# A change to a kernel

A Trainium2 kernel in raw Bass. Each change is traced through the code before it is run; then its result is given, and at the end why.

## The inputs

From the reference program:

~~~python
D_MODEL = 1024
BATCH = 1
SEQ = 512
DEPTH = 2
CHUNK = 64
D_HEAD = 64
QBLOCK = 128
ROPE_THETA = 10000.0
EPS = 1e-6
A_HEADS = 4
A_DV = 2 * D_HEAD
B_HEADS = 8
B_LOOKBACK = 8
B_BAND = (B_LOOKBACK + 1) * CHUNK
B_MAX_REL = 256
B_REL_SIZE = CHUNK + B_MAX_REL
C_HEADS = 4
C_DV = 2 * D_HEAD
N_BRANCH = 3
D_FF = 2816
A_QK = A_HEADS * 2 * D_HEAD
A_V = A_HEADS * A_DV
B_QKV = B_HEADS * D_HEAD
C_QK = C_HEADS * D_HEAD
C_V = C_HEADS * C_DV
SPLITS = (A_QK, A_QK, A_V, B_QKV, B_QKV, B_QKV, C_QK, C_QK, C_V, C_V, N_BRANCH * D_MODEL)
IN_COLS = sum(SPLITS)
DEPTH_2 = 1
ATT_HEADS = 8
ATT_HEAD_DIM = 64
ATT_WIDTH = ATT_HEADS * ATT_HEAD_DIM
ATT_PATTERNS = ((128, 1), (512, 4), (2048, 16))
ATT_BLOCK = 128
SSD_HEADS = 8
SSD_HEAD_DIM = 64
SSD_WIDTH = SSD_HEADS * SSD_HEAD_DIM
SSD_GROUPS = 2
SSD_STATE = 128
SSD_CHUNK = 128
SSD_CONV_CH = SSD_WIDTH + 2 * SSD_GROUPS * SSD_STATE
DT_MIN = 0.001
DT_MAX = 0.1
LRU_WIDTH = 512
LRU_BLOCKS = 8
LRU_C = 8.0
CONV_WIDTH = 4
def setup_inputs(seed=0):
    out = dict(first_inputs(seed))
    for name, value in second_inputs(seed + 1).items():
        if name != "x":
            out[name + "_2"] = value
    return out
def setup_inputs(seed=0):
    import zlib
    import numpy as np
    out = dict(_drawn_inputs(seed))
    spreads = {}
    factors = {'ffn1_norm': 3.103,
     'a_q_norm': 4.287,
     'a_k_norm': 4.213,
     'a_lambda_q1': 3.581,
     'a_subln': 9.904,
     'b_q_norm': 8.0,
     'b_k_norm': 8.0,
     'c_out_norm': 5.909,
     'ffn2_norm': 4.622,
     'ssd_conv_b_2': 17.988,
     'ssd_d_2': 37.432,
     'ssd_norm_2': 23.272,
     'lru_ba_2': 200.0,
     'lru_bx_2': 200.0,
     'a_lambda_q2': 3.668,
     'b_rel_bias': 2.902,
     'norm_mix_2': 5.355,
     'ssd_dt_bias_2': 4.889,
     'ssd_a_log_2': 5.742,
     'lru_conv_w_2': 26.016,
     'lru_conv_b_2': 64.0,
     'lru_wa_2': 64.0,
     'lru_wx_2': 41.296,
     'lru_lambda_2': 64.0,
     'norm_ffn_2': 8.0}
    for name, (base, spread) in spreads.items():
        noise = np.random.default_rng([zlib.crc32(name.encode()), seed]).standard_normal(out[name].shape)
        drawn = base * np.exp(spread * noise) if base else spread * noise
        out[name] = __import__('jax').numpy.asarray(drawn.astype(out[name].dtype))
    for name, factor in factors.items():
        out[name] = (out[name] * factor).astype(out[name].dtype)
    return out
~~~

## The kernel

This version passes the check below. Parts that the changes do not touch are left out, as marked.

~~~python
import math
from dataclasses import dataclass, field
import numpy as np
import concourse.bass as bass
from concourse import mybir
from concourse.alu_op_type import AluOpType as ALU
F32 = mybir.dt.float32
F32R = mybir.dt.float32r
ACT = mybir.ActivationFunctionType
P = 128
T = 512
D = 1024
KD = 8
KB = 1024
NEG = -1.0e30
# ... lines 16 to 29 left out
    at, out = 0, {}
# ... lines 31 to 40 left out
VEC, NVEC = vec_layout()
# ... lines 42 to 46 left out
class Steps:
    def __init__(self, nc, name, by=1):
        self.sem, self.by, self.n, self.at, self.counted = nc.alloc_semaphore(name), by, 0, {}, False
    def up(self, *keys):
        self.n += self.by
        for k in keys:
            if self.counted:
                assert self.at[k] == self.n, k
            else:
                assert k not in self.at, k
                self.at[k] = self.n
        return self.sem, self.by
    def sig(self, *keys):
        return self.sem, max(self.at[k] for k in keys) if self.counted else 0
    def total(self):
        return self.sem, max(self.at.values()) if self.counted else 0
# ... lines 63 to 65 left out
    def then_inc(self, sem, by):
        return self
    def wait_ge(self, sem, value):
        return self
# ... lines 70 to 76 left out
        self.engine, self.past = engine, {}
        self.dma_start = engine.dma_start
    def wait_ge(self, sem, value):
        if value > self.past.get(id(sem), 0):
            self.past[id(sem)] = value
            self.engine.wait_ge(sem, value)
# ... lines 83 to 161 left out
    def chunk(self, at, ticks, kt, n, loads, src, pre=(), post=(), gone=(), ext=False):
# ... lines 163 to 165 left out
        before = [self.mix(*x) for x in pre]
# ... lines 167 to 186 left out
    def fill(self, key, at, banks, chunks, need=None):
# ... lines 188 to 216 left out
        cs, at = [], self.now
# ... lines 218 to 221 left out
        banks = [2 * self.side, 2 * self.side + 1, 2 - 2 * self.side, 3 - 2 * self.side]
# ... lines 223 to 248 left out
def plan_ffn(p, st, keep):
    _, _, wd, l, _ = FFN[st]
    at = {}
# ... lines 252 to 258 left out
        at[0, name] = p.now
        p.fill((st, 0, name), p.now, banks, pieces(0, name, 8), need)
    def product(b, name, banks, need=None):
        at[b, name] = p.now
# ... lines 263 to 277 left out
    def down(g, last):
# ... lines 279 to 281 left out
        if last:
            steps = [(kb, m) for kb in range(2) for m in (0, 2, 4)] + [(0, 6), (1, 6)]
            home = {0: (4, 5), 2: (0, 1), 4: (2, 3), 6: (4, 5)}
        else:
            steps = [(kb, q + m) for q in (0, 4) for kb in range(2) for m in (0, 2)]
# ... lines 287 to 316 left out
    at["end"] = p.now
    return at
class Kernel:
    def __init__(self, nc, dram):
        self.nc, self.d = nc, dram
        self.bank = [nc.alloc_psum_tensor(f"bank{i}", [P, T], F32)[:, :] for i in range(8)]
        self.pe, self.act, self.dve = (Steps(nc, f"s_{n}_steps") for n in ("tensor", "scalar", "vector"))
# ... lines 324 to 330 stand in the diff
        for i in range(2):
            self.steps[f"table{i}"] = Steps(nc, f"s_table{i}_landed", 16)
            self.steps[f"swap{i}"] = Steps(nc, f"s_swap{i}_landed", 16)
        self.memory()
        self.layout()
    def sig(self, ref):
        return self.steps[ref[0]].sig(ref[1])
    def sb(self, name, cols, at, dt=F32):
        return self.nc.alloc_sbuf_tensor_at(f"k_{name}", [P, cols], dt, offset=at)[:, :]
    def memory(self):
# ... lines 341 to 349 left out
        hi, lo = sb("xh", 8 * T, xo, F32R), sb("xl", 8 * T, xo + 16 * KB, F32R)
        self.XN = [(tile(hi, i), tile(lo, i)) for i in range(8)]
        at = base + 48 * KB
# ... lines 353 to 357 left out
        self.C = C = sb("const", NCONST, at)
# ... lines 359 to 364 left out
        self.vec = sb("vec", NVEC, ph + 102 * KB)
        self.lamv = sb("lamv", 512, ph + 100 * KB)
# ... lines 367 to 398 left out
        self.XC, self.TAB2 = f("xc2", 4, 82), f("tab2", 2, 90)
# ... lines 400 to 406 stand in the diff
    def x_ready(self, st, k):
        if st == 0:
            return (f"x{k}", "x")
        before = st - 1
# ... lines 411 to 413 left out
        self.at = {}
        p.open_more(-9.0, None)
        for st in range(8):
# ... lines 417 to 424 left out
    def plan_mixer(self, p, st, l):
        at = {"start": p.now}
        out = lambda eng, job: (lambda m: (eng, ("out", st, job, m)))
        turns = lambda job: (lambda m: ("act" if m % 2 == 0 else "dve", ("out", st, job, m)))
        lin = lambda job, c0, n, eng: at.update({job: p.linear((st, job), "w_in", l, 0, KD, c0, n, out(eng, job))})
# ... lines 430 to 433 left out
        for job, c0 in (("bq", 1536), ("bk", 2048)):
# ... lines 435 to 455 left out
        at["end"] = p.now
        return at
    def plan_mixer2(self, p, st):
        at = {"start": p.now}
        turns = lambda job: (lambda m: ("act" if m % 2 == 0 else "dve", ("out", st, job, m)))
        def lin(job, c0, n, eng, name="w_in_2", r0=0, kts=KD):
            at[job] = p.linear((st, job), name, 0, r0, kts, c0, n, lambda m: (eng, ("out", st, job, m)))
        lin("q", 0, 512, "dve")
        lin("k", 512, 512, "act")
        lin("dt", 3072, 128, "dve")
        at["v"] = p.tokens((st, "v"), "w_in_2", 0, 1024, turns("v"))
# ... lines 467 to 479 stand in the diff
    def three(self, e, o, x, c, wh, wl, moving, first, end, ahead, marks):
        xh, xl, kx = x
        a, b = ((wh, wl), (xh, xl)) if moving else ((xh, xl), (wh, wl))
        e.wait_ge(*self.act.sig(("wh", c.i), ("xh",) + kx))
        e.matmul(o, a[0], b[0], start=first, stop=False, skip_group_check=True)
        e.wait_ge(*self.dve.sig(("xl",) + kx))
        if len(ahead) > 1:
            e.wait_ge(*self.sig(ahead[1]))
        if moving:
            e.matmul(o, wh, xl, start=False, stop=False, skip_group_check=True)
# ... lines 490 to 502 left out
    def pe_linear(self, e, groups, x, key):
        t, tile_ = groups[0].at, 0
        for g in groups:
            nt, k0, kts = len(g.banks), 0, sum(c.kt for c in g.chunks)
            for c in g.chunks:
                wh, wl = self.parts(c)
                for m in range(nt):
                    cols = slice(m * P, (m + 1) * P)
                    for k in range(c.kt):
                        yield t
                        t += 1
                        end, last = k0 + k == kts - 1, k == c.kt - 1
# ... lines 515 to 520 left out
    def pe_tokens(self, e, g, x, key):
        t, k0 = g.at, 0
        for c in g.chunks:
            wh, wl = self.parts(c)
            for m in range(4):
                s = slice(m * P, (m + 1) * P)
                for k in range(2):
                    yield t
                    t += 1
                    end = k0 + k == KD - 1
                    xh, xl, kx = x(k0 + k)
# ... lines 532 to 558 left out
    def pe_plain(self, e, st, name, row):
        g = self.p.group[st, 0, name]
        t, w = g.at, BLOCKS[0][1]
        for h, c in enumerate(g.chunks):
            wh, wl = self.parts(c)
            for m in range(4):
                for jj in range(2):
# ... lines 566 to 568 left out
                    end = row == "2" and j == 3
# ... lines 570 to 573 left out
    def pe_down(self, e, st, part, last):
        nf = BLOCKS[2 * part][1] // P
        steps = [(kb, m) for kb in range(2) for m in (0, 2, 4)] + [(0, 6), (1, 6)]
        if not last:
            steps = [(kb, q + m) for q in (0, 4) for kb in range(2) for m in (0, 2)]
        for kb, m0 in steps:
# ... lines 580 to 583 left out
            for m in range(2):
                cols = slice(m * P, (m + 1) * P)
                for k in range(nf):
                    yield t
                    t += 1
                    end, spent = kb == 1 and k == nf - 1, m == 1 and k == nf - 1
# ... lines 590 to 593 left out
    def pe_ffn(self, e, st):
# ... lines 595 to 599 left out
        for b in range(1, NB):
# ... lines 601 to 609 left out
            yield from self.pe_block(e, st, b, "P3", "S4", False)
        yield from self.pe_down(e, st, NB // 2 - 1, True)
    def pe_main(self, e):
        un = lambda st: (lambda k: self.UN[k] + ((st, "u", k),))
        xn = lambda st: (lambda k: self.XN[k] + ((st, "n", k),))
        for st in range(8):
# ... lines 616 to 618 left out
            elif st == 6:
                yield from self.pe_linear(e, at["q"], un(st), (st, "q"))
# ... lines 621 to 627 stand in the diff
                    yield from self.pe_linear(e, at["wo", g], y, (st, "wo", g))
            else:
# ... lines 630 to 649 left out
    def sp_main(self, e):
# ... lines 651 to 653 left out
        for n, (uid, count, free, source) in enumerate(self.p.transfers):
            for k in ahead.get(n, ()):
                e.dma_start(X3[:, k:k + 1, :], x[:, k:k + 1, :]).then_inc(*self.steps[f"x{k}"].up("x"))
# ... lines 657 to 661 left out
            e.dma_start(dst, src).then_inc(*self.steps[f"raw{uid}"].up(count))
        out = self.d["out"].rearrange("(k p) n -> p k n", p=P)
        for k in range(KD):
            e.wait_ge(*self.dve.sig(("y", k)))
            e.dma_start(out[:, k, :], self.X[k]).then_inc(*self.steps["out"].up(k))
        e.wait_ge(*self.steps["out"].here())
# ... lines 668 to 709 left out
        if st not in FFN:
# ... lines 711 to 715 left out
    def act_entry(self, e, st, k):
        s = self.SC[6 + k % 2]
        e.wait_ge(*self.sig(self.x_ready(st, k)))
        if st == 0:
            e.wait_ge(*self.steps["vec"].total())
# ... lines 721 to 772 left out
    def act_ffn_sums(self, e, st, q):
# ... lines 774 to 779 left out
        for name, src, key in (("S3", s, "ss"), ("S2", s, "s2"), ("S1", self.SC[9], "sq_"), ("S4", s, "s4")):
# ... lines 781 to 787 left out
            for i, j in enumerate(two):
                e.activation(self.SX[name][j][0], half(src, i), ACT.Copy).then_inc(*self.act.up(("xh", st, name, j)))
    def dve_ffn_sums(self, e, st, q):
        t = self.ffn_sums_ticks(st, q)
        s, d, qs, two = self.SC[6 + q], self.SC[8], self.SC[9], (2 * q, 2 * q + 1)
        def rests(name, src):
            for i, j in enumerate(two):
                hi, lo = self.SX[name][j]
                e.wait_ge(*self.act.sig(("xh", st, name, j)))
                e.tensor_tensor(lo, half(src, i), hi.bitcast(F32), ALU.subtract).then_inc(*self.dve.up(("xl", st, name, j)))
# ... lines 798 to 805 left out
        for i, j in enumerate(two):
            e.wait_ge(*self.dve.sig(("xl", st, "S3", j)))
# ... lines 808 to 813 left out
        if q:
            e.wait_ge(*self.dve.sig(("xl", st, "S1", 1)))
# ... lines 816 to 821 left out
        for i, j in enumerate(two):
            e.wait_ge(*self.dve.sig(("xl", st, "S1", two[1])))
# ... lines 824 to 840 left out
    def dve_plain(self, e, st):
        for t in range(4):
            yield self.at[st][0, "B22"] + 10.3 + 2 * t
            g = self.p.group[st, 0, "B22"]
            e.wait_ge(*self.pe.sig(("done", st, 0, "B22", t)))
# ... lines 846 to 849 left out
    def turned(self, b):
        if b == 0:
            return [(self.SC[t], ("up", t)) for t in range(4)]
# ... lines 853 to 859 stand in the diff
    def pe_turns(self, e, st, b):
        for q in range(BLOCKS[b][1] // P):
# ... lines 862 to 869 left out
            elif q > 1:
                e.wait_ge(*self.dve.sig(("xl", st, "h") + self.h_key(b, q - 2)))
            elif b:
                nf = BLOCKS[b - 1][1] // P
                back = nf - 2 + q if nf % 2 == 0 else nf - 1 - q
                e.wait_ge(*self.dve.sig(("xl", st, "h") + self.h_key(b - 1, back)))
# ... lines 876 to 879 left out
    def act_turns(self, e, st, b):
        for q in range(BLOCKS[b][1] // P):
# ... lines 882 to 887 left out
            e.activation(self.H[i][0], self.bank[6 + q % 2], ACT.Copy).then_inc(*self.act.up(("xh", st, "h", part, i)))
    def dve_turns(self, e, st, b):
        for q in range(BLOCKS[b][1] // P):
# ... lines 891 to 893 left out
            e.wait_ge(*self.act.sig(("xh", st, "h", part, i)))
            e.tensor_tensor(lo, self.bank[6 + q % 2], hi.bitcast(F32), ALU.subtract).then_inc(*self.dve.up(("xl", st, "h", part, i)))
# ... lines 896 to 898 left out
        w, banks = BLOCKS[b][1], self.p.group[st, b, "P1"].banks
# ... lines 900 to 1017 left out
                e.tensor_tensor(lo, self.SC[7 + (k - 1) % 2], hi.bitcast(F32), ALU.subtract).then_inc(*self.dve.up(("xl", st, "n", k - 1)))
    def qk_tiles(self, st):
        l, at, out = st // 3, self.at[st], []
        sg = 8 * l
        gains = {"aq": self.sm2[:, sg:sg + 1], "ak": self.vc(f"ak_{l}"), "bq": self.sm2[:, sg + 1:sg + 2], "bk": self.vc(f"bk_{l}")}
        for job in ("aq", "ak", "bq", "bk"):
# ... lines 1024 to 1035 left out
        for job, m, i, t, home, bank, gain, sums, s, r, mm_ in self.qk_tiles(st):
# ... lines 1037 to 1048 left out
        for job, m, i, t, home, bank, gain, sums, s, r, mm_ in self.qk_tiles(st):
# ... lines 1050 to 1072 left out
        for job, m, i, t, home, bank, gain, sums, s, r, mm_ in self.qk_tiles(st):
# ... lines 1074 to 1089 left out
        for job in ("cq", "ck"):
# ... lines 1091 to 1094 left out
    def pool_rotate(self, e, st):
        for n, (job, m, i, t, home, s) in enumerate(self.rotations(st)):
# ... lines 1097 to 1105 left out
            for r in range(0, P, 32):
                e.dma_start(s[r:r + 32, :], home[r ^ 32:(r ^ 32) + 32, :]).then_inc(*self.steps[f"swap{i % 2}"].up(("swap", st, job, m, r)))
    def dve_rotate(self, e, st, job, m, i, home, s):
        e.wait_ge(*self.steps[f"swap{i % 2}"].sig(("swap", st, job, m, 96)))
        e.wait_ge(*self.steps["const"].total())
# ... lines 1111 to 1115 left out
        for job, m, i, t, home, s in self.rotations(st):
# ... lines 1117 to 1133 left out
    def attention(self, st, kind):
        at = self.at[st]
        if kind == "a":
            start, end = at["start"] + 82.0, at["phase2"] - 18.0
            ring = lambda i: self.SC[(i // 2) % 4] if i % 2 == 0 else self.SC[4 + (i // 2) % 3]
            q = [(self.QKA[t], self.QKA[4 + t], self.LA[t], self.LA[4 + t]) + self.QKH[t % 2] for t in range(4)]
            ready = [(("dve", ("rot", st, "aq", t)), ("dve", ("rot", st, "ak", t))) for t in range(4)]
            v = lambda h, kt: self.QKA[8 + kt][:, h * P:(h + 1) * P]
            return dict(start=start, step=(end - start) / 37.0, ring=ring, q=q, ready=ready, v=v, dv=P, vjob="av", heads=1,
                        tab=lambda h: (self.TAB[1], ("table1", (st, "mask"))))
        ring = lambda i: self.SC[2 * ((i // 2) % 3) + i % 2]
        if kind == "b":
            start, end = at["phase2"] + 3.0, at["phase3"] - 1.0
            q = [(self.QKB[t], self.QKB[4 + t], self.LB[t], self.LB[4 + t]) + self.QKH[t % 2] for t in range(4)]
            ready = [(("dve", ("qn", st, "bq", t)), ("dve", ("qn", st, "bk", t))) for t in range(4)]
# ... lines 1149 to 1155 stand in the diff
        return dict(start=start, step=(end - start) / 37.0, ring=ring, q=q, ready=ready, v=v, dv=64, vjob="v", heads=2,
                    tab=lambda h: (self.TAB2[h % 2], (f"table{h % 2}", (st, "alibi", h))))
# ... lines 1158 to 1164 stand in the diff
                e.wait_ge(*self.pe.sig(("score", st, kind, 8 * t - 10)))
            elif kind == "b":
                e.wait_ge(*self.pe.sig(("score", st, "a", 30)))
            e.activation(qh, q, ACT.Copy).then_inc(*self.act.up(("qh", st, kind, t)))
            e.activation(kh, k, ACT.Copy).then_inc(*self.act.up(("kh", st, kind, t)))
# ... lines 1170 to 1176 stand in the diff
    def scores(self, e, outs, q, k, qcols, kcols, marks):
        qh, ql = q
        kh, kl = k
        for n, (x, y) in enumerate(((qh, kh), (ql, kh), (qh, kl))):
# ... lines 1181 to 1184 left out
    def pe_attention(self, e, st, kind):
        a = self.attention(st, kind)
# ... lines 1187 to 1326 left out
            e.tensor_tensor(y[t][1], self.bank[7], y[t][0].bitcast(F32), ALU.subtract).then_inc(*self.dve.up(("xl", st, "y", i, t), ("pair", st, kind, t)))
# ... lines 1328 to 1377 left out
        e.tensor_tensor(y[1], r, y[0].bitcast(F32), ALU.subtract).then_inc(*self.dve.up(("xl", st, "y", i, m)))
# ... lines 1379 to 1405 left out
        at = (0, 4 * P, 7 * P, 9 * P)
# ... lines 1407 to 1438 left out
        at = (0, 4 * P, 7 * P, 9 * P)
# ... lines 1440 to 1479 left out
                        e.tensor_tensor(self.MLO[k], dst, self.MHI[k].bitcast(F32), ALU.subtract).then_inc(*self.dve.up(("xl", st, "merged", k)))
# ... lines 1481 to 1488 left out
        for job in ("cq", "ck"):
# ... lines 1490 to 1521 left out
    def pool_tables(self, e, st):
        yield self.at[st]["start"] + 64.5
        e.wait_ge(*self.pe.sig(("done", st, "ak", 3)))
        e.dma_start(self.TAB[1], self.d["maskA"]).then_inc(*self.steps["table1"].up((st, "mask")))
        a = self.attention(st, "b")
        for h in range(8):
# ... lines 1528 to 1533 left out
            e.dma_start(self.TAB[s], self.d["relT"][st // 3, h]).then_inc(*self.steps[f"table{s}"].up((st, "rel", h)))
        r = self.retention_ticks(st)
        for h in range(4):
# ... lines 1537 to 1539 left out
            e.dma_start(self.TAB[s], self.d["decay"][h]).then_inc(*self.steps[f"table{s}"].up((st, "decay", h)))
    def m2_drains(self, st, job, n=1):
        at = self.at[st][job]
# ... lines 1543 to 1562 left out
    def dve_m2_xc(self, e, st):
        for j in range(2):
            for m, t, bank in self.m2_drains(st, ("xc", j)):
                yield t + 0.4
                e.wait_ge(*self.pe.sig(("done", st, ("xc", j), m)))
                self.conv_taps(e, bank, self.XC[2 * j + m], "lcw", "lcb", 2 * j + m, 4, [("out", st, ("xc", j), m)])
    def act_m2_gelu(self, e, st):
        for j in range(2):
            for m, t, bank in self.m2_drains(st, ("gelu", j)):
                yield self.at[st]["gelu", j][0].at + 16.4 + 0.1 * m
                e.wait_ge(*self.pe.sig(("done", st, ("gelu", j), m)))
                self.table(e, "gelu", False)
                e.activation(self.GE[2 * j + m], bank, ACT.Gelu_apprx_tanh).then_inc(*self.act.up(("out", st, ("gelu", j), m)))
# ... lines 1576 to 1587 left out
    def dve_m2_xbc(self, e, st):
        for m, t, bank in self.m2_drains(st, "xbc"):
            yield t + 0.4
            e.wait_ge(*self.pe.sig(("done", st, "xbc", m)))
            self.conv_taps(e, bank, self.CV[m], "cw", "cb", m, 8, [("out", st, "xbc", m)])
    def act_m2_xbc(self, e, st):
        for m, t, bank in self.m2_drains(st, "xbc"):
            yield t + 4.5
            e.wait_ge(*self.dve.sig(("out", st, "xbc", m)))
# ... lines 1597 to 1605 stand in the diff
            yield t + 5.0 * i
            e.wait_ge(*self.dve.sig(("out", st, ("xc", q), 1)))
            e.wait_ge(*self.steps["wb"].total())
# ... lines 1609 to 1615 stand in the diff
    def lru_tiles(self, m):
        i = m % 2
        return self.SC[6 + 2 * i], self.SC[7 + 2 * i], (self.AV[2 * m] if m < 2 else (self.ACC, self.R)[i])
    def act_lru(self, e, st, q):
        t, banks = self.lru_ticks(st, q), self.lru_banks(st, q)
        two = (2 * q, 2 * q + 1)
        sp, nsp = self.sm3[:, 296:300], self.sm3[:, 300:304]
        for i, m in enumerate(two):
# ... lines 1624 to 1626 left out
            if q:
                e.wait_ge(*self.dve.sig(("xl", st, "y", 1, m - 2)))
# ... lines 1629 to 1649 left out
        for m in two:
            r, g, a = self.lru_tiles(m)
            yield t + 20.0 + 3 * (m % 2)
            e.wait_ge(*self.dve.sig(("lru", st, m)))
            y = self.Y2[self.y2(1, m)]
            if m == 3:
                e.wait_ge(*self.pe.sig(("score", st, "m2", 30)))
            e.activation(y[0], r, ACT.Copy).then_inc(*self.act.up(("xh", st, "y", 1, m)))
    def dve_lru(self, e, st, q):
# ... lines 1659 to 1673 left out
        for m in two:
# ... lines 1675 to 1681 left out
            e.wait_ge(*self.act.sig(("out", st, ("gelu", m // 2), m % 2)))
            e.tensor_tensor(r, r, self.GE[m], ALU.mult).then_inc(*self.dve.up(("lru", st, m)))
            yield t + 21.0 + 3 * (m % 2)
            y = self.Y2[self.y2(1, m)]
            e.wait_ge(*self.act.sig(("xh", st, "y", 1, m)))
            e.tensor_tensor(y[1], r, y[0].bitcast(F32), ALU.subtract).then_inc(*self.dve.up(("xl", st, "y", 1, m)))
# ... lines 1688 to 1730 left out
    def dve_steps(self, e, st):
# ... lines 1732 to 1742 left out
        e.tensor_tensor(b3(s["dt"]), b3(b[:, 0:32]), bc8(self.vec[:, c:c + 8]), ALU.add).then_inc(*self.dve.up(("dtb", st)))
# ... lines 1744 to 1757 left out
    def act_steps(self, e, st):
# ... lines 1759 to 1763 left out
        e.activation(self.sm3[:, 256:264], self.vec[:, c:c + 8], ACT.Exp).then_inc(*self.act.up(("av", st)))
        yield t + 27.0
        e.wait_ge(*self.dve.sig(("decraw", st)))
        if self.loaded not in ("natural_log_exp_and_others", "exp_and_others"):
            self.table(e, "exp_and_others")
        e.activation(s["dec"], s["dec"], ACT.Exp).then_inc(*self.act.up(("dec", st)))
        e.activation(self.sm3[:, 264:296], s["tot"], ACT.Exp).then_inc(*self.act.up(("cdec", st)))
    def ssd_ticks(self, st):
        x = self.at[st]["xbc"]
        t = done_tick(x[1], 1)
        u = done_tick(x[3], 1)
        out = {("xdt", c): t + 8.0 + 3 * c for c in range(4)}
# ... lines 1776 to 1782 stand in the diff
    def pe_ssd_setup(self, e, st):
        t = self.ssd_ticks(st)
        for c in range(4):
            yield t["xdt", c]
            b = self.bank[4 + c]
            e.wait_ge(*self.act.sig(("ct", st, 3)))
            e.wait_ge(*self.sig((("dve", ("max", st, "m2", 30)), ("dve", ("max", st, "m2", 31)), ("act", ("pt", st, "m2", 31)),
                                 ("dve", ("pair", st, "m2", 3)))[c]))
# ... lines 1791 to 1793 left out
        for g in range(2):
            yield t["bc", g]
            e.wait_ge(*self.act.sig(("ct", st, 6 + g)))
            e.wait_ge(*self.dve.sig(("xdt", st, 2 * g + 1)))
# ... lines 1798 to 1804 left out
    def pe_ssd_state(self, e, st):
        t = self.ssd_ticks(st)
        for c in range(3):
            yield t["state", c]
            e.wait_ge(*self.dve.sig(("xdc", st, c)))
# ... lines 1810 to 1824 left out
    def dve_ssd_setup(self, e, st):
        t, s = self.ssd_ticks(st), self.ssd_steps()
        r3 = lambda a: a.rearrange("p (h n) -> p h n", h=8)
        for c in range(4):
            yield t["xdt", c] + 0.8
            e.wait_ge(*self.pe.sig(("xT", st, c)))
            e.wait_ge(*self.dve.sig(("dt", st)))
            e.tensor_tensor(r3(self.XDT[c]), r3(self.bank[4 + c]), self.spread(s["dt"], c), ALU.mult).then_inc(*self.dve.up(("xdt", st, c)))
        for c in range(3):
            yield t["state", c] - 1.0
            e.wait_ge(*self.act.sig(("dec", st)))
# ... lines 1836 to 1843 stand in the diff
            if c == 0:
                e.tensor_copy(self.PRV[0], self.bank[7]).then_inc(*self.dve.up(("prev", st, 0)))
# ... lines 1846 to 1848 left out
            e.tensor_tensor(r3(self.PRV[c]), r3(self.PRV[c - 1]), self.spread(self.sm3[:, 264:296], c), ALU.mult).then_inc(*self.dve.up())
            e.wait_ge(*self.dve.here())
            e.tensor_tensor(self.PRV[c], self.PRV[c], self.bank[7], ALU.add).then_inc(*self.dve.up(("prev", st, c)))
# ... lines 1852 to 1854 left out
    def pe_ssd_heads(self, e, st):
        t, s = self.ssd_ticks(st), self.ssd_steps()
        for q in range(4):
            for j in range(2):
                h = 2 * q + j
                yield t["head", q] + 0.5 * j
# ... lines 1861 to 1867 left out
                    i = e.matmul(b[:, c * P:(c + 1) * P], col, self.tri, start=True, stop=True, skip_group_check=True)
                i.then_inc(*self.pe.up(("seg", st, h)))
# ... lines 1870 to 1876 stand in the diff
                e.wait_ge(*self.dve.sig(("lc", st, h)))
                e.wait_ge(*self.dve.sig(("prev", st, 2)))
                for c in range(4):
                    x = slice(c * P, (c + 1) * P)
                    i = e.matmul(o[base:base + 64, x], self.XDT[c][:, h * 64:(h + 1) * 64], L[:, x], start=c == 0, stop=c == 0, skip_group_check=True)
                    if c:
                        i = e.matmul(o[base:base + 64, x], self.PRV[c - 1][:, h * 64:(h + 1) * 64], C[:, x], start=False, stop=True,
                                     skip_group_check=True)
                i.then_inc(*self.pe.up(("y", st, h)))
    def act_ssd_heads(self, e, st):
        t = self.ssd_ticks(st)
        for q in range(4):
            for j in range(2):
# ... lines 1890 to 1892 left out
                e.wait_ge(*self.pe.sig(("seg", st, h)))
# ... lines 1894 to 1902 left out
    def dve_ssd_heads(self, e, st):
        t, s = self.ssd_ticks(st), self.ssd_steps()
        for q in range(4):
            for j in range(2):
# ... lines 1907 to 1910 left out
                e.wait_ge(*self.steps["seg"].total())
                e.wait_ge(*self.dve.sig(("ncs", st)))
                for c in range(4):
                    x = slice(c * P, (c + 1) * P)
                    i = e.scalar_tensor_tensor(out=L[:, x], in0=self.bank[4 + j][:, x], scalar=s["ncs"][:, c * 8 + h:c * 8 + h + 1],
                                               in1=self.SEG[:, x], op0=ALU.add, op1=ALU.add)
                    i.then_inc(*self.dve.up(*([("lmask", st, h)] if c == 3 else [])))
            for j in range(2):
                h = 2 * q + j
                L, C = self.ssd_tiles(h)
                yield t["head", q] + 4.2 + 0.8 * j
                e.wait_ge(*self.act.sig(("ct", st, 6 + h // 4)))
# ... lines 1923 to 1929 stand in the diff
            e.wait_ge(*self.dve.here())
            e.scalar_tensor_tensor(out=x, in0=x, scalar=0.5, in1=self.Z2[q], op0=ALU.mult, op1=ALU.mult).then_inc(*self.dve.up(("yg", st, q)))
    def pe_ssd_norm(self, e, st, g):
        yield self.ssd_ticks(st)["norm", g]
# ... lines 1934 to 1936 left out
    def act_ssd_norm(self, e, st, g):
        t = self.ssd_ticks(st)["norm", g]
        for j in range(2):
# ... lines 1940 to 1948 stand in the diff
        self.table(e, "natural_log_exp_and_others")
        self.act_rstd(e, self.R, self.bank[7], 1.0 / 256, 1, ("srstd", st, g))
        for j in range(2):
            m = 2 * g + j
            yield t + 4.0 + j
            e.wait_ge(*self.dve.sig(("sn", st, m)))
# ... lines 1955 to 1957 left out
            e.activation(y[0], self.CV[m], ACT.Copy).then_inc(*self.act.up(("xh", st, "y", 2, m)))
    def dve_ssd_norm(self, e, st, g):
# ... lines 1960 to 1967 left out
        for j in range(2):
            m = 2 * g + j
            e.scalar_tensor_tensor(out=self.CV[m], in0=self.CV[m], scalar=self.vc("sn", m), in1=self.R, op0=ALU.mult,
                                   op1=ALU.mult).then_inc(*self.dve.up(("sn", st, m)))
        for j in range(2):
# ... lines 1973 to 1975 left out
            e.wait_ge(*self.act.sig(("xh", st, "y", 2, m)))
            e.tensor_tensor(y[1], self.CV[m], y[0].bitcast(F32), ALU.subtract).then_inc(*self.dve.up(("xl", st, "y", 2, m)))
    def dve_m2_out(self, e, st):
        for part in range(3):
            for m in range(KD):
                g = self.at[st]["wo", part][m // 2]
                yield done_tick(g, m % 2) + 0.4
                before = ("dve", ("x", st, part - 1, m)) if part else self.x_ready(st, m)
                self.dve_residual(e, st, part, m, 1.0, ("done", st, "wo", part, m), g.banks[m % 2], before)
# ... lines 1985 to 1987 left out
    def act_m2_out(self, e, st):
        for m in range(KD):
# ... lines 1990 to 2002 stand in the diff
            yield self.at[st]["start"] + 34.0 if t == 0 else a["start"] + (8 * t - 0.4) * a["step"]
# ... lines 2004 to 2012 stand in the diff
        e.memset(self.WB, 0.0).then_inc(*self.dve.up(("wbzero", st)))
    def table(self, e, name, put=True):
# ... lines 2015 to 2023 left out
    def act_start(self, e):
        yield -20.0
        e.dma_start(self.vec, self.d["vpack"]).then_inc(*self.steps["vec"].up("vec"))
# ... lines 2027 to 2029 left out
    def dve_start(self, e):
# ... lines 2031 to 2034 left out
        for k in range(KD):
            yield -8.8 + 2.0 * (k // 2) + 0.1 * k
            if k == 0:
                e.wait_ge(*self.steps["vec"].total())
                e.wait_ge(*self.pe.sig(("warm", 3)))
            self.dve_entry(e, 0, k)
    def pool_start(self, e):
# ... lines 2042 to 2048 stand in the diff
        self.act_softplus(e, self.sm3[:, 296:300], self.sm3[:, 300:304], ("lamexp",))
# ... lines 2050 to 2053 left out
    def dve_params(self, e):
        c = lambda i: self.sm2[:, i:i + 1]
        yield 4.2
        e.wait_ge(*self.steps["vec"].total())
        for i, n in enumerate(("n1_0", "n2_0", "n1_1", "n2_1", "nf2")):
            c0 = VEC[n][0] + 4
            e.tensor_scalar(self.neg[:, 4 * i:4 * i + 4], self.vec[:, c0:c0 + 4], -1.0, None, ALU.mult).then_inc(*self.dve.up())
        lam = VEC["lam"][0]
        e.tensor_scalar(self.sm3[:, 296:300], self.vec[:, lam:lam + 4], -1.0, None, ALU.mult).then_inc(*self.dve.up(("lamneg",)))
# ... lines 2063 to 2067 left out
            e.tensor_scalar(c(o + 2), self.vc(f"sub_{l}"), 1.0 - lam_init, None, ALU.mult).then_inc(*self.dve.up())
        for l in range(2):
# ... lines 2070 to 2076 stand in the diff
                                   c(o + 5)).then_inc(*self.dve.up(("lamdot", l)))
        yield 24.0
# ... lines 2079 to 2112 left out
        for st in FFN:
            s += [self.pe_ffn_norm(e, st)] + [self.pe_turns(e, st, b) for b in range(NB)]
        for st in (1, 4, 6):
            s.append(self.pe_mixer_norm(e, st))
        for st in (1, 4):
            s += [self.pe_qk(e, st), self.pe_attention(e, st, "a"), self.pe_attention(e, st, "b"), self.pe_heads(e, st, "a"),
                  self.pe_retention(e, st), self.pe_heads(e, st, "c")]
        s += [self.pe_attention(e, 6, "m2"), self.pe_steps(e, 6), self.pe_lru(e, 6, 0), self.pe_lru(e, 6, 1), self.pe_ssd_setup(e, 6),
              self.pe_ssd_state(e, 6), self.pe_ssd_heads(e, 6), self.pe_ssd_norm(e, 6, 0), self.pe_ssd_norm(e, 6, 1)]
# ... lines 2122 to 2126 left out
        for st in FFN:
            s += [self.act_ffn_norm(e, st), self.act_ffn_sums(e, st, 0), self.act_ffn_sums(e, st, 1), self.act_plain(e, st),
                  self.act_blocks(e, st), self.act_downs(e, st)] + [self.act_turns(e, st, b) for b in range(NB)]
        for st in (1, 4):
# ... lines 2131 to 2136 left out
              self.act_attention(e, 6, "m2"), self.act_pairs(e, 6, "m2", 0), self.act_steps(e, 6), self.act_m2_gelu(e, 6),
# ... lines 2138 to 2142 left out
        for st in FFN:
            s += [self.dve_ffn_norm(e, st), self.dve_ffn_sums(e, st, 0), self.dve_ffn_sums(e, st, 1), self.dve_plain(e, st),
                  self.dve_blocks(e, st), self.dve_downs(e, st)] + [self.dve_turns(e, st, b) for b in range(NB)]
        for st in (1, 4):
# ... lines 2147 to 2152 left out
              self.dve_halves(e, 6, "m2"), self.dve_attention(e, 6, "m2"), self.dve_pairs(e, 6, "m2", 0), self.dve_steps(e, 6),
# ... lines 2154 to 2159 left out
        for st in (1, 4):
# ... lines 2161 to 2187 left out
def constants():
# ... lines 2189 to 2208 left out
    alibi = np.stack([np.where(ok, -s * r + np.log(np.maximum(cnt, 1)), NEG) for s in slopes]).astype(f)
    seg = np.tile(np.where(np.arange(P)[None, :] >= p, 0.0, NEG), (1, 4)).astype(f)
# ... lines 2211 to 2214 left out
def host_arrays(inp):
# ... lines 2216 to 2246 left out
    lam = np.concatenate([a[f"a_lambda_{n}"][l] for l in range(2) for n in ("q1", "k1", "q2", "k2")])
# ... lines 2248 to 2264 left out
~~~

## The check

Each version is built for the chip and then run in the instruction-level simulator with its race detector on. The run must end, and the outputs must be finite and agree with the reference within bounds. A version can fail by a data race, a semaphore race, a deadlock, NaN or inf, wrong values, a read of memory that it has not written, or a refusal by the build. The simulator fills memory that was never written with NaN and refuses most reads of bytes that still belong to an earlier tile.

## Change 1, to the kernel above

~~~diff
--- before.py
+++ after.py
@@ -324,7 +324,7 @@
         self.steps = {"pe": self.pe, "act": self.act, "dve": self.dve}
         for i in range(RAW + XRAW):
             self.steps[f"raw{i}"] = Steps(nc, f"s_raw{i}_landed", 16)
-        for n in ("vec", "const", "wb", "seg", "out"):
+        for n in ("vec", "const", "lam", "wb", "seg", "out"):
             self.steps[n] = Steps(nc, f"s_{n}_landed", 16)
         for i in range(KD):
             self.steps[f"x{i}"] = Steps(nc, f"s_x{i}_landed", 16)
@@ -400,7 +400,7 @@
         self.WB = sb("wbd", 8 * P, ph + 94 * KB)
         self.QKH2 = [tuple(f("qkh2", 2, 98, F32R)), tuple(f("qki2", 2, 44, F32R))]
         self.CV, self.XDT, self.BTK, self.CBT = f("cv2", 8, 48), f("xdt", 4, 64), f("btk", 2, 72), f("cbt", 2, 76)
-        self.PRV, self.XDC, self.SEG = f("prv", 3, 80), f("xdc", 1, 86)[0], f("seg", 1, 88)[0]
+        self.PRV, self.XDC, self.SEG = f("prv", 3, 80), f("xdc", 1, 90)[0], f("seg", 1, 92)[0]
     def vc(self, n, i=0):
         c = VEC[n][0] + i
         return self.vec[:, c:c + 1]
@@ -467,13 +467,13 @@
         for j in range(2):
             lin(("gelu", j), 3080 + 256 * j, 256, "act")
             lin(("xc", j), 3592 + 256 * j, 256, "dve")
+        lin("xbc", 2048, 1024, "dve")
         lin("z", 1536, 512, "dve")
-        lin("xbc", 2048, 1024, "dve")
         for g, r0 in enumerate((0, 1024, 512)):
             if g == 2:
                 p.open_more(p.now, ("pe", ("spent", len(p.chunks) - 1)))
             at["wo", g] = p.linear((st, "wo", g), "w_out_2", 0, r0, 4, 0, D, lambda m, g=g: ("dve", ("x", st, g, m)))
-        at["z"][1].need, at["xbc"][1].need = [("act", ("i", st, 1))], [("act", ("i", st, 3))]
+        at["xbc"][1].need, at["wo", 0][0].need = [("act", ("i", st, 1))], [("act", ("i", st, 3))]
         p.drained[4], p.drained[5] = (("dve", ("lmask", st, h)) for h in (6, 7))
         at["end"] = p.now
         return at
@@ -621,7 +621,7 @@
                 yield from self.pe_linear(e, at["k"], xn(st), (st, "k"))
                 yield from self.pe_linear(e, at["dt"], xn(st), (st, "dt"))
                 yield from self.pe_tokens(e, at["v"], xn(st), (st, "v"))
-                for job in (("gelu", 0), ("xc", 0), ("gelu", 1), ("xc", 1), "z", "xbc"):
+                for job in (("gelu", 0), ("xc", 0), ("gelu", 1), ("xc", 1), "xbc", "z"):
                     yield from self.pe_linear(e, at[job], xn(st), (st, job))
                 for g in range(3):
                     y = lambda k, g=g: self.Y2[self.y2(g, k)] + ((st, "y", g, k),)
@@ -853,7 +853,7 @@
         _, u, v, _, _ = self.ffn_tiles(b)
         return [(u[0], ("h", b, 0)), (u[1], ("h", b, 1)), (v[0], ("h", b, 2)), (v[1], ("h", b, 3))]
     def turn_tick(self, st, b, q):
-        return (self.at[st][0, "B22"] + 20.0 if b == 0 else self.at[st][b, "P3"] + 12.0) + 1.6 * q
+        return (self.at[st][0, "B22"] + 30.0 if b == 0 else self.at[st][b, "P3"] + 12.0) + 1.6 * q
     def h_key(self, b, q):
         nf = BLOCKS[b][1] // P
         return b // 2, (b % 2) * nf + q
@@ -1149,7 +1149,7 @@
             v = lambda h, kt: self.QKB[8 + kt][:, h * 64:(h + 1) * 64]
             return dict(start=start, step=(end - start) / 37.0, ring=ring, q=q, ready=ready, v=v, dv=64, vjob="bv", heads=2,
                         tab=lambda h: (self.TAB[h % 2], (f"table{h % 2}", (st, "rel", h))))
-        start, end = at["start"] + 56.0, at["z"][1].at + 12.0
+        start, end = at["start"] + 56.0, at["xbc"][1].at + 8.0
         q = [(self.QK2[t], self.QK2[4 + t], self.L2[t], self.L2[4 + t]) + self.QKH2[t % 2] for t in range(4)]
         ready = [(("dve", ("out", st, "q", t)), ("act", ("out", st, "k", t))) for t in range(4)]
         v = lambda h, kt: self.QK2[8 + kt][:, h * 64:(h + 1) * 64]
@@ -1158,7 +1158,7 @@
     def act_halves(self, e, st, kind):
         a = self.attention(st, kind)
         for t, (q, k, ql, kl, qh, kh) in enumerate(a["q"]):
-            yield a["start"] + (8 * t - 2.5) * a["step"]
+            yield a["start"] + (8 * t - 8.0 if t else -2.5) * a["step"]
             for ref in a["ready"][t]:
                 e.wait_ge(*self.sig(ref))
             if t > 1:
@@ -1170,7 +1170,7 @@
     def dve_halves(self, e, st, kind):
         a = self.attention(st, kind)
         for t, (q, k, ql, kl, qh, kh) in enumerate(a["q"]):
-            yield a["start"] + (8 * t - 2.0) * a["step"]
+            yield a["start"] + (8 * t - 7.5 if t else -2.0) * a["step"]
             e.wait_ge(*self.act.sig(("kh", st, kind, t)))
             e.tensor_tensor(ql, q, qh.bitcast(F32), ALU.subtract).then_inc(*self.dve.up())
             e.tensor_tensor(kl, k, kh.bitcast(F32), ALU.subtract).then_inc(*self.dve.up(("kl", st, kind, t)))
@@ -1597,9 +1597,9 @@
             self.table(e, "silu", False)
             e.activation(self.CV[m], self.CV[m], ACT.Silu).then_inc(*self.act.up(("ct", st, m)))
     def lru_ticks(self, st, q):
-        return self.at[st]["z"][q].at + (2.0 if q == 0 else 18.0)
+        return (self.at[st]["xbc"][0].at if q == 0 else self.at[st]["z"][1].at) + 2.0
     def lru_banks(self, st, q):
-        return self.at[st]["xc", 1][0].banks if q == 0 else self.at[st]["z"][1].banks
+        return self.at[st]["xc", 1][0].banks if q == 0 else self.at[st]["z"][0].banks
     def pe_lru(self, e, st, q):
         t, banks = self.lru_ticks(st, q), self.lru_banks(st, q)
         for i, m in enumerate((2 * q, 2 * q + 1)):
@@ -1609,7 +1609,7 @@
             if i:
                 e.wait_ge(*self.act.sig(("i", st, m - 1)))
             else:
-                e.wait_ge(*self.dve.sig(("out", st, ("xc", 1), 1) if q == 0 else ("out", st, "z", 3)))
+                e.wait_ge(*self.dve.sig(("out", st, ("xc", 1), 1) if q == 0 else ("out", st, "z", 1)))
             e.matmul(self.bank[banks[0]], self.WB[:, m * P:(m + 1) * P], self.XC[m], start=True, stop=True, skip_group_check=True)
             e.matmul(self.bank[banks[1]], self.WB[:, (4 + m) * P:(5 + m) * P], self.XC[m], start=True, stop=True,
                      skip_group_check=True).then_inc(*self.pe.up(("ri", st, m)))
@@ -1776,7 +1776,7 @@
         out.update({("bc", g): u + 6.0 + 1.5 * g for g in range(2)})
         out.update({("state", c): u + 10.0 + 4.5 * c for c in range(3)})
         out.update({("head", q): u + 14.6 + 7.5 * q for q in range(4)})
-        out.update({("norm", g): out["head", 2 * g + 1] + 13.0 for g in range(2)})
+        out.update({("norm", g): out["head", 2 * g + 1] + 16.0 for g in range(2)})
         return out
     def spread(self, a, c):
         return a[:, c * 8:c * 8 + 8].rearrange("p (h o) -> p h o", o=1).broadcast_to([P, 8, 64])
@@ -1836,8 +1836,7 @@
             if c:
                 e.wait_ge(*self.pe.sig(("state", st, c - 1)))
             else:
-                e.wait_ge(*self.act.sig(("xh", st, "y", 1, 3)))
-                e.wait_ge(*self.dve.sig(("xl", st, "y", 1, 3), ("xdt", st, 3)))
+                e.wait_ge(*self.dve.sig(("xl", st, "y", 1, 1), ("xdt", st, 3)))
             e.tensor_tensor(r3(self.XDC), r3(self.XDT[c]), self.spread(s["dec"], c), ALU.mult).then_inc(*self.dve.up(("xdc", st, c)))
             yield t["state", c] + 1.5
             e.wait_ge(*self.pe.sig(("state", st, c)))
@@ -1870,7 +1869,7 @@
             for j in range(2):
                 h = 2 * q + j
                 L, C = self.ssd_tiles(h)
-                yield t["head", q] + 6.5 + 0.8 * j
+                yield t["head", q] + 9.0 + 0.8 * j
                 o, base = self.bank[6], 64 * j
                 if j == 0:
                     e.wait_ge(*self.dve.sig(("skip", st, q - 1)) if q else self.act.sig(("btk", st, 1)))
@@ -1923,7 +1922,7 @@
                 e.tensor_tensor(C, C, self.CV[6 + h // 4], ALU.mult).then_inc(*self.dve.up())
                 e.wait_ge(*self.act.sig(("lexp", st, h), ("cbt", st, h // 4)))
                 e.tensor_tensor(L, L, self.CBT[h // 4], ALU.mult).then_inc(*self.dve.up(("lc", st, h)))
-            yield t["head", q] + 9.0
+            yield t["head", q] + 12.0
             e.wait_ge(*self.pe.sig(("y", st, 2 * q + 1)))
             x = self.CV[q]
             e.scalar_tensor_tensor(out=x, in0=x, scalar=self.vc("dsk", q), in1=self.bank[6], op0=ALU.mult, op1=ALU.add).then_inc(*self.dve.up(("skip", st, q)))
@@ -1940,9 +1939,7 @@
             m = 2 * g + j
             yield t - 7.5 * (1 - j) - 3.0
             e.wait_ge(*self.dve.sig(("yg", st, m)))
-            e.wait_ge(*self.dve.sig(("rs", 6, "sn", 0) if g else ("lru", st, 3)))
-            if g == 0 and j == 0:
-                e.wait_ge(*self.act.sig(("xh", st, "y", 1, 3)))
+            e.wait_ge(*self.dve.sig(("rs", 6, "sn", 0) if g else ("xl", st, "y", 1, 3)))
             e.activation(self.SC[8 + j], self.CV[m], ACT.Square).then_inc(*self.act.up(("ysqr", st, m)))
         yield t + 1.0
         e.wait_ge(*self.pe.sig(("ysum", st, g)))
@@ -1990,13 +1987,6 @@
             yield done_tick(self.at[st]["wo", 2][m // 2], m % 2) + 0.9
             self.act_entry(e, st + 1, m)
     def pool_m2(self, e, st):
-        yield self.at[st]["start"] + 33.0
-        e.wait_ge(*self.dve.sig(("wbzero", st)))
-        for i, n in enumerate(("lru_wa_2", "lru_wx_2")):
-            for m in range(4):
-                for j in range(2):
-                    o = (i * 4 + m) * P + j * 64
-                    e.dma_start(self.WB[j * 64:j * 64 + 64, o:o + 64], self.d[n][0, 2 * m + j]).then_inc(*self.steps["wb"].up((i, m, j)))
         a = self.attention(st, "m2")
         for h in range(8):
             t, s = h // 2, h % 2
@@ -2004,9 +1994,18 @@
             if t:
                 e.wait_ge(*self.dve.sig(("max", st, "m2", 8 * t - 2 + s)))
             e.dma_start(self.TAB2[s], self.d["alibi"][h]).then_inc(*self.steps[f"table{s}"].up((st, "alibi", h)))
-        yield self.lru_ticks(st, 1) + 25.0
-        e.wait_ge(*self.dve.sig(("xl", st, "y", 1, 3)))
+            if h == 1:
+                self.pool_gates(e, st)
+        yield a["start"] + 34.0 * a["step"]
+        e.wait_ge(*self.dve.sig(("max", st, "m2", 31)))
         e.dma_start(self.SEG, self.d["segmask"]).then_inc(*self.steps["seg"].up("seg"))
+    def pool_gates(self, e, st):
+        e.wait_ge(*self.dve.sig(("wbzero", st)))
+        for i, n in enumerate(("lru_wa_2", "lru_wx_2")):
+            for m in range(4):
+                for j in range(2):
+                    o = (i * 4 + m) * P + j * 64
+                    e.dma_start(self.WB[j * 64:j * 64 + 64, o:o + 64], self.d[n][0, 2 * m + j]).then_inc(*self.steps["wb"].up((i, m, j)))
     def dve_wb(self, e, st):
         yield self.at[st]["start"] + 10.0
         e.wait_ge(*self.dve.sig(("r", st)))
@@ -2042,7 +2041,7 @@
         yield -20.0
         e.wait_ge(*self.steps["x7"].sig("x"))
         e.dma_start(self.C, self.d["cpack"]).then_inc(*self.steps["const"].up("const"))
-        e.dma_start(self.lamv, self.d["lampack"]).then_inc(*self.steps["const"].up("lam"))
+        e.dma_start(self.lamv, self.d["lampack"]).then_inc(*self.steps["lam"].up("lam"))
     def act_params(self, e):
         yield 21.8
         e.wait_ge(*self.dve.sig(("lamneg",)))
@@ -2070,7 +2069,7 @@
             o = 8 * l
             yield 20.0 + 0.1 * l
             s, lv = self.SC[5], self.lamv[:, l * 256:(l + 1) * 256]
-            e.wait_ge(*self.steps["const"].total())
+            e.wait_ge(*self.steps["lam"].total())
             e.wait_ge(*self.dve.here())
             e.tensor_tensor_reduce(s[:, 0:64], lv[:, 0:64], lv[:, 64:128], 1.0, 0.0, ALU.mult, ALU.add, c(o + 4)).then_inc(*self.dve.up())
             e.tensor_tensor_reduce(s[:, 64:128], lv[:, 128:192], lv[:, 192:256], 1.0, 0.0, ALU.mult, ALU.add,
~~~

### Trace

1. Hunks in order.
 - A semaphore "lam" is added.
 - XDC moves from offset 86 to 90, and SEG from 88 to 92.
 - Planner: xbc goes before z. The `need` of z[1] is dropped, and wo 0[0] gets `("i", st, 3)`.
 - `pe_main` follows the same job order.
 - `turn_tick` for block 0 goes from +20 to +30.
 - The m2 attention end is now xbc[1].at + 8.
 - The qh/kh splits for t > 0 move 5.5 steps earlier, for every attention kind.
 - `lru_ticks`: q=0 follows xbc[0], q=1 follows z[1]; the q=1 banks are z[0].banks. The `pe_lru` wait becomes `("out", st, "z", 1)`.
 - The SSD norm, y and skip ticks move later.
 - XDC's first write waits for xl y 1 1 instead of y 1 3.
 - The SSD Square waits for `("xl", st, "y", 1, 3)`; its act wait is dropped.
 - `pool_m2` moves the gate DMAs after alibi 1, and SEG now waits for max 31.
 - lampack counts on "lam", and `dve_params` waits for it.

2. "lam". const now gets one up (cpack) and lam one up (lampack). The printed lamv reader waits `self.steps["lam"].total()` = 16. Other const waits need cpack. `_landed` semaphores are made with by=16, a multiple of 16 as a DMA requires. Closed.

3. SBUF bytes. A tile is 2 KiB. tab2 holds 90-94, so XDC is TAB2[0] and SEG is TAB2[1]. WB starts at 94 and takes 8*128*4 = 4096 bytes, so nothing spills. XC holds 82-90, and PRV (80-86) still covers XC[0] and XC[1].

4. Does XDC overwrite a table in use? TAB2[0] last serves score 30. `pe_ssd_setup` waits for `("max", st, "m2", 30)` for c=0 and max 31 for c=1. The DVE then makes xdt 3, and XDC's write waits for xdt 3. For SEG, the DMA waits for max 31, the last use of TAB2[1], and readers wait `self.steps["seg"].total()`. Both ordered.

5. PRV[1] and PRV[2] over XC[0] and XC[1]: the q=0 LRU reads those, and it ends in xl y 1 1, which is waited for before the c=0 work. XC[2] and XC[3] are no longer overlaid by XDC or SEG, so dropping the y 1 3 wait is consistent. What else lives at 80-82 is left out.

6. Banks. Linear groups alternate two sides of banks 0-3. q=0 uses the banks of xc 1, next written by xbc[1], whose `need` is i 1. q=1 uses the banks of z[0], next written by wo 0[0], whose `need` is i 3. Before that, `pe_lru` waits for out z 1, the second drain of z[0]. Closed by these three references.

7. Gates. `pool_gates` waits for wbzero, issued near start+10, then posts 16 DMAs; `self.steps["wb"].total()` guards the PE reads. Its place after alibi 1 is ahead of the h=2 wait on max 6, so no table wait is in front of it.

8. Tick arithmetic for the new order. `pe_linear` does `t += 1` per (m, k). A group of xbc or z has two tiles (xbc has x[3] for 1024 columns), with k over 8, so it takes 16 ticks. `act_m2_gelu` drains at `.at + 16.4`, which agrees. Let Z = z[0].at. Then z[1].at = Z+16, and u = done_tick(xbc[3], 1) is about Z. The body of done_tick is left out, but silu at t+4.5 and bc at u+6 fit a completion tick. Any gap between xbc and z would put u before Z.

9. LRU q=1 on ACT and DVE:
 - t = z[1].at + 2 = Z+18.
 - ACT's `yield t + 20.0 + 3 * (m % 2)` for m=3 gives Z+41. There ACT writes y[0] and increments `("xh", st, "y", 1, 3)`.
 - DVE's `yield t + 21.0 + 3 * (m % 2)` gives Z+42. There DVE waits `self.act.sig(("xh", st, "y", 1, 3))`, then increments `("xl", st, "y", 1, 3)`.

10. SSD norm g=0 on ACT:
 - head 1 = u + 14.6 + 7.5 = u+22.1, and norm 0 = u+22.1+16 = u+38.1.
 - The Square with j=0 yields `t - 7.5 * (1 - j) - 3.0` = u+27.6, about Z+27.6. With j=1 it is about Z+35.1.
 - At j=0 it waits `self.dve.sig(("rs", 6, "sn", 0) if g else ("xl", st, "y", 1, 3))`.

11. Is the xh for m=3 already issued on ACT by then? ACT's order comes from ticks: Square j=0 at 27.6, xh y 1 3 at 41. The Square is placed about 13 ticks earlier. ACT stops on a DVE count that the DVE reaches only after ACT's xh 3, which stands behind the stop in ACT's own stream. The cycle is ACT wait (xl 3) -> DVE wait (xh 3) -> ACT instruction behind the wait. ScalarE's queue is strict FIFO by the Trainium skill's TensorE page ("Matmul & The Clock Gate"), so nothing later on ACT gets past.

12. Could the margin be a misreading? It would take u > Z+13.4, nearly a whole group after xbc's last matmul, while z[0] starts when xbc ends. In the kernel before the change, q=1 had t = z[1].at+18, which was xbc[0].at+2, so xh 3 stood at xbc[0].at+25. The Square stood past xbc[3]'s end, beyond xbc[0].at+64. The order was right then; swapping the jobs inverted it, and the +3 on norm regains only 3 ticks. The merge of the step generators is left out, but each yields a tick and is collected in one list per engine, so sorting by tick is the evident reading.

13. Does anything detect this earlier in Python? In the uncounted pass `sig` returns 0, and in the counted pass `at[k]` already exists, so a forward reference on another engine builds silently.

14. Remaining places. The yg wait for Z2[0] at u+26.6 follows z's first drain. Early splits for t > 1 keep the wait `("score", st, kind, 8 * t - 10)`; score 6 for t=2 is due before step 8, and the exact score tick is left out. Block 0 turns at +30 rest on dve_plain ticks up to +16.3, so they remain later.

15. Weighing. Memory reuse in steps 3-6 closes on printed waits. The certain fault is the ACT/DVE cycle of steps 9-11, met on every run because it lies in program order. The forecast is a hang in stage 6, with uncertainty only from the hidden merge and done_tick.

Verdict before the run: it deadlocks (chance of passing: 14 in 100).

### Result

The version failed with a data race.

~~~text
RaceCondition: Single-core race (core 0)
READ(k_lc_99) without proper synchronization with prior op WRITE(k_tab2_109) that updates s_table1_landed to 240, but this READ only waited on s_table1_landed >= 208. The prior op is SDMA packets on SWDGE queue 0 (qPoolDynamic) engines 0,1,2,3,4,5,6,7,8,9,10,11,12,13,14,15 (#125 on engine 0).
Prior Instruction I-1388 :  PL DMACopy out=[dt.float32@k_tab2_109_set+512:[[1024, 128], [1, 512]]] in=[dt.float32@in_alibi_set+65536:[[512, 128], [1, 512]]] queue=qPoolDynamic mode=Copy oob_is_err=True cce_op=AluOpType.bypass single_packet=False ant_dge_precooked=False  update:S[s_table1_landed]+=16
Current Instruction I-22527 :  PE Matmult out=[dt.float32@bank6_set:[[512, 128], [1, 512]]] in=[dt.float32r@k_qkh_100_set+1024:[[2048, 64], [1, 512]], dt.float32r@k_lc_99_set+1536:[[2048, 64], [1, 128]]] start_tensor_calc=False stop_tensor_calc=False tile_size=(64, 128) tile_position=(0, 0) 
~~~

## Trying a fix

The message sets the DMA into `TAB2[1]` that raises table1 to 240 against a stage-4 matmul reading `k_lc_99` that waited only for 208. Stages 1 and 4 each give table1 seven ups of 16, 224 together, so 240 is alibi 1 of stage 6. Alibi 0 and 1 skip the `if t:` wait; the `wbzero` wait in front of them held them back until the change moved it into `pool_gates`, behind alibi 1. Pool then runs ahead into stage 4's bytes. The wait belongs before both, after the yield. Hidden behind this is the cycle of steps 9-11: Square 0 at Z+27.6 waits for `xl y 1 3`, whose `xh` ACT issues at Z+41. Adding 16 to the norm tick puts Square at about Z+43.6; both norms move together.

~~~diff
--- before.py
+++ after.py
@@ -1777,5 +1777,5 @@
         out.update({("state", c): u + 10.0 + 4.5 * c for c in range(3)})
         out.update({("head", q): u + 14.6 + 7.5 * q for q in range(4)})
-        out.update({("norm", g): out["head", 2 * g + 1] + 16.0 for g in range(2)})
+        out.update({("norm", g): out["head", 2 * g + 1] + 32.0 for g in range(2)})
         return out
     def spread(self, a, c):
@@ -1994,4 +1994,6 @@
             if t:
                 e.wait_ge(*self.dve.sig(("max", st, "m2", 8 * t - 2 + s)))
+            else:
+                e.wait_ge(*self.dve.sig(("wbzero", st)))
             e.dma_start(self.TAB2[s], self.d["alibi"][h]).then_inc(*self.steps[f"table{s}"].up((st, "alibi", h)))
             if h == 1:
~~~

Both first alibi DMAs again follow `wbzero`, as in the passing kernel, and that signal comes at start+10, before their tick at start+34. The later norm puts ACT's Square behind its own `xh` of m=3 and still ends near Z+74, before `wo` 2 at about Z+96. The risk is stage 6 itself, which the race kept unproven: the LRU's second half now overlaps the SSD heads, and `ssd_tiles` is left out. That keeps the chance moderate. Chance of passing: 66 in 100.

The patched version failed with a data race.

~~~text
RaceCondition: Single-core race (core 0)
WRITE(k_sc_65) without proper synchronization with prior op READ(k_sc_65) which is DVE instruction #3027, but this WRITE is only synchronized with DVE instructions through #3026.
Prior Instruction I-11618 : DVE TensorTensor wait:S[s_scalar_steps]>=1835 out=[dt.float32@k_xc2_108_set+1024:[[2048, 128], [1, 512]]] in=[dt.float32@k_sc_65_set+3584:[[5120, 128], [1, 512]], dt.float32@k_xc2_108_set+1024:[[2048, 128], [1, 512]]] op=AluOpType.mult  update:S[s_vector_steps]++1
Current Instruction I-5292 : ACT Activation wait:S[s_tensor_steps]>=1348 out=[dt.float32@k_sc_65_set+3584:[[5120, 128], [1, 512]]] in=[dt.float32@bank5_set:[[512, 128], [1, 512]], 0, 1, 0] func=ActivationFunctionType.Exp  update:S[s_scalar_steps]++1
~~~

### A second try, on top of the first

The first race is gone and stage 6 is reached: another fault shows that it hid. DVE's LRU multiply reads `k_sc_65` at +3584, which is SC[7], and writes XC[2], so it is m=2 of q=1. ACT's Exp from bank 5, likely head 3's tile from `ssd_tiles`, overwrites SC[7], synchronized only through DVE 3026, one short of 3027. `lru_tiles(2)` holds SC[6] and SC[7]. The change runs q=1 from Z+18 to Z+42, across heads 0 to 3 (from Z+14.6), and moved the SEG load, whose wait for `xl y 1 3` had held back the masks. The heads must follow the LRU in tick and by semaphore. Starting at u+43 they come after Z+42; ACT and DVE both wait for `xl y 1 3`. The norms then return to +16.

~~~diff
--- before.py
+++ after.py
@@ -1776,6 +1776,6 @@
         out.update({("bc", g): u + 6.0 + 1.5 * g for g in range(2)})
         out.update({("state", c): u + 10.0 + 4.5 * c for c in range(3)})
-        out.update({("head", q): u + 14.6 + 7.5 * q for q in range(4)})
-        out.update({("norm", g): out["head", 2 * g + 1] + 32.0 for g in range(2)})
+        out.update({("head", q): u + 43.0 + 7.5 * q for q in range(4)})
+        out.update({("norm", g): out["head", 2 * g + 1] + 16.0 for g in range(2)})
         return out
     def spread(self, a, c):
@@ -1885,4 +1885,6 @@
     def act_ssd_heads(self, e, st):
         t = self.ssd_ticks(st)
+        yield t["head", 0]
+        e.wait_ge(*self.dve.sig(("xl", st, "y", 1, 3)))
         for q in range(4):
             for j in range(2):
@@ -1909,5 +1911,5 @@
                 e.wait_ge(*self.act.sig(("cexp", st, h)))
                 e.wait_ge(*self.steps["seg"].total())
-                e.wait_ge(*self.dve.sig(("ncs", st)))
+                e.wait_ge(*self.dve.sig(("ncs", st), ("xl", st, "y", 1, 3)))
                 for c in range(4):
                     x = slice(c * P, (c + 1) * P)
~~~

The last LRU half ends at Z+42, before the first head at about Z+43, so neither new wait stands in front of what it waits for, and SC[6] to SC[9] are free by then. Norm 1 lands near Z+81.5 and its parts near Z+87, before `wo` 2 at Z+96. The risks lie in left-out lines: scratch used by the z drains, GE's place, and memory that `open_more` hands over around `wo` 2. Chance of passing: 62 in 100.

The patched version passed the check.

The run ended without a race, and the outputs agreed; the patched version was not run on a chip. It cures both races and gives up the overlap of LRU q=1 with the SSD heads. It delays all the heads by 28.4 ticks, although only one shared tile was reported: counted from the first of the xbc and z groups, the heads were planned at 110.6 before the change, at 78.6 after it and at 107 now. For the reported read of SC[7], "in tick and by semaphore" is too strong: at the new ticks ACT's `xh` of m=3 has already waited for `("lru", st, 3)`, which the DVE raises after that read. The DVE's subtract for `xl y 1 3` reads SC[8] later still, and a wait for `("lru", st, 3)` does not count this read. "heads 0 to 3" should read the four head pairs, q from 0 to 3, which start at Z+14.6, 22.1, 29.6 and 37.1. Neither new wait was tested alone. The message gives the tile, SC[7], and bank 5 fits an odd head; that it was head 3 was guessed, since `ssd_tiles` is left out. The delay of all the heads rests on that unseen assignment.

## Why change 1 failed

The rule, which the Trainium skill's overview gives, is that engines run independently and only a semaphore orders them; `yield` only places instructions in a stream. `dve_wb` waits for `("r", st)` of stage 6 before its memset, so `wbzero` had held every later Pool DMA behind stage 6's norm. A chip would be harmed too: PE could read alibi values as operand remainders.

The second fault falls under the same rule: a scratch tile may be rewritten by another engine only after a wait that counts its last read. Before the change, ACT's `xh` of m=3, with its wait for `("lru", st, 3)`, stood ahead of the heads in ACT's stream, and the SEG load's wait for `xl y 1 3` held back the masks. The change put the heads before that `xh` and replaced the SEG wait.

The trace in hindsight. Step 7 went wrong. It says "Its place after alibi 1 is ahead of the h=2 wait on max 6, so no table wait is in front of it", looking only at what precedes the gates. It never asked what the removed `wbzero` wait had held back. Step 4 checked only the last use of the tables, and step 15's "Memory reuse in steps 3-6 closes" missed their first write.

Step 4 also accepted max 31 for SEG without asking what else the old wait for `("xl", st, "y", 1, 3)` had held back: the masks of the heads, whose scratch meets the LRU's. Keeping the old wait would not have been enough: at the changed ticks the DVE's masks, due by about Z+19, would have waited for a load that waits for the DVE's own `xl` at Z+42, a deadlock. Steps 8 to 11 placed both in time but looked only for a cycle.

That recount holds if u is about Z, and the cycle is likely real in the failing version, but it was not run, since the race stopped it first. Step 15 was unfounded in calling it "certain" and "met on every run", and the verdict of a deadlock was false. In the patched version the Square stands at u+56, after xh 3 and xl 3 at Z+42.

To carry over. When a block that begins with a wait is moved later in one engine's stream, or a wait is replaced, list the instructions that the old wait held back. When ticks move, list also the instructions that now change places. For each write among them, a DMA or a compute instruction, find a wait or an explicit drain, direct or through a chain of waits, that proves the earlier work on other engines, and off TensorE on its own engine too, has finished with the target bytes.
